# A change to a kernel

A Trainium2 kernel in Tile for eight cores. Each change is traced through the code before it is run; then its result is given, and at the end why.

## The inputs

From the reference program:

~~~python
D_MODEL = 1024
BATCH = 1
SEQ = 2048
DEPTH = 1
PLE_DIM = 256
MIX_WIDTH = D_MODEL
HEAD_DIM = 64
ATT_WIDTH = MIX_WIDTH // 2
N_ATT_HEADS = ATT_WIDTH // HEAD_DIM
SG_WIDTH = MIX_WIDTH - ATT_WIDTH
N_SG_GROUPS = 8
SG_GROUP_DIM = SG_WIDTH // N_SG_GROUPS
CHUNK = 128
Q_BLOCK = 128
D_FF = 4 * D_MODEL
IN_PROJ_WIDTH = 3 * ATT_WIDTH + N_ATT_HEADS + 2 * SG_WIDTH
EPS = 1e-6
kernel_name = "hybrid_fox_gmlp_sandwich_ple"
_drawn_inputs = setup_float32
def setup_float32(seed: int = 0) -> dict:
    key = jax.random.key(0)
    ks = jax.random.split(key, 24)
    n = jax.random.normal
    f32 = jnp.float32
    def gain(k, shape):
        return 1.0 + 0.05 * n(k, shape, f32)
    x = n(ks[0], (BATCH, SEQ, D_MODEL), f32)
    p = n(ks[1], (DEPTH, BATCH, SEQ, PLE_DIM), f32)
    w_in = n(ks[2], (DEPTH, D_MODEL, IN_PROJ_WIDTH), f32) * D_MODEL ** -0.5
    f_bias = (jnp.linspace(1.0, 5.0, N_ATT_HEADS, dtype=f32)[None, :]
              + 0.1 * n(ks[3], (DEPTH, N_ATT_HEADS), f32))
    sg_ln_g = gain(ks[4], (DEPTH, SG_WIDTH))
    sg_ln_b = 0.02 * n(ks[5], (DEPTH, SG_WIDTH), f32)
    sg_w = n(ks[6], (DEPTH, N_SG_GROUPS, CHUNK, CHUNK), f32) * CHUNK ** -0.5
    sg_b = 1.0 + 0.02 * n(ks[7], (DEPTH, N_SG_GROUPS, CHUNK), f32)
    att_out_g = gain(ks[8], (DEPTH, ATT_WIDTH))
    sg_out_g = gain(ks[9], (DEPTH, SG_WIDTH))
    w_out = n(ks[10], (DEPTH, MIX_WIDTH, D_MODEL), f32) * MIX_WIDTH ** -0.5
    pre_mix_g = gain(ks[11], (DEPTH, D_MODEL))
    post_mix_g = gain(ks[12], (DEPTH, D_MODEL))
    pre_ffn_g = gain(ks[13], (DEPTH, D_MODEL))
    post_ffn_g = gain(ks[14], (DEPTH, D_MODEL))
    w_ff1 = n(ks[15], (DEPTH, D_MODEL, D_FF), f32) * D_MODEL ** -0.5
    w_ff2 = n(ks[16], (DEPTH, D_FF, D_MODEL), f32) * D_FF ** -0.5
    ple_w = n(ks[17], (DEPTH, PLE_DIM, D_MODEL), f32) * PLE_DIM ** -0.5
    ple_gate_w = n(ks[18], (DEPTH, D_MODEL, D_MODEL), f32) * D_MODEL ** -0.5
    ple_gate_b = 0.02 * n(ks[19], (DEPTH, D_MODEL), f32)
    return {"x": x, "p": p, "w_in": w_in, "f_bias": f_bias,
            "sg_ln_g": sg_ln_g, "sg_ln_b": sg_ln_b, "sg_w": sg_w, "sg_b": sg_b,
            "att_out_g": att_out_g, "sg_out_g": sg_out_g, "w_out": w_out,
            "pre_mix_g": pre_mix_g, "post_mix_g": post_mix_g,
            "pre_ffn_g": pre_ffn_g, "post_ffn_g": post_ffn_g,
            "w_ff1": w_ff1, "w_ff2": w_ff2,
            "ple_w": ple_w, "ple_gate_w": ple_gate_w, "ple_gate_b": ple_gate_b}
def setup_float32(seed=0):
    import zlib
    import numpy as np
    out = dict(_drawn_inputs(seed))
    spreads = {}
    factors = {'sg_ln_g': 25.573, 'sg_ln_b': 59.997, 'sg_b': 45.445, 'ple_gate_b': 29.08}
    for name, (base, spread) in spreads.items():
        noise = np.random.default_rng([zlib.crc32(name.encode()), seed]).standard_normal(out[name].shape)
        drawn = base * np.exp(spread * noise) if base else spread * noise
        out[name] = __import__('jax').numpy.asarray(drawn.astype(out[name].dtype))
    for name, factor in factors.items():
        out[name] = (out[name] * factor).astype(out[name].dtype)
    return out
def setup_inputs():
    return {k: jnp.asarray(v).astype(jnp.bfloat16) for k, v in setup_float32(0).items()}
~~~

## The kernel

This version passes the check below. Parts that the changes do not touch are left out, as marked.

~~~python
import numpy as np
from concourse import bass, mybir
from concourse.libnrt import PhysicalAddress, get_dma_mask_from_physical, logical_to_physical_core_id
BF = mybir.dt.bfloat16
F32 = mybir.dt.float32
AF = mybir.ActivationFunctionType
ALU = mybir.AluOpType
AX = mybir.AxisListType
GROUP = [list(range(8))]
EPS = 1e-6
NORM_MAX = 192.0
DECAY_HI = 56.0
DECAY_LO = 25.0
def input_shard_spec():
    return {}
def kernel(tc, ins, outs):
    nc = tc.nc
    pool_cm = tc.sbuf_pool(name="sb", bufs=1)
    pool = pool_cm.__enter__()
    psum_cm = tc.psum_pool(name="ps", bufs=1)
    psum = psum_cm.__enter__()
    E = mybir.EngineType
    ms = tc.manual_schedule(engines={E.PE, E.Activation, E.SP, E.DVE, E.Pool})
    def T(name, shape, dt, off, bufs=1):
        return pool.tile(shape, dt, name=name, tag=name, offset=off, bufs=bufs)
    O_WOUT, O_FF1, O_GATE, O_PLEW, O_BC = 0, 16384, 81920, 98304, 102400
    O_MISC, O_X, O_PLEV, O_H, O_A, O_B = 110592, 115200, 119296, 123392, 131584, 172672
    wout = T("wout", [128, 8, 1024], BF, O_WOUT)
    wff1 = T("wff1", [128, 8, 4096], BF, O_FF1)
    plew = T("plew", [128, 2, 1024], BF, O_PLEW)
    pmg = T("pmg", [128, 1024], BF, O_BC)
    pfg = T("pfg", [128, 1024], BF, O_BC + 2048)
    gbb = T("gbb", [128, 1024], BF, O_BC + 4096)
    lng = T("lng", [128, 512], BF, O_BC + 6144)
    lnb = T("lnb", [128, 512], BF, O_BC + 7168)
    mo = [O_MISC]
    def M(name, shape, dt):
        n = int(np.prod(shape[1:])) * (2 if dt == BF else 4)
        n = (n + 31) // 32 * 32
        t = T(name, shape, dt, mo[0])
        mo[0] += n
        assert mo[0] <= O_X, mo[0]
        return t
    ident = M("ident", [128, 128], BF)
    tri = M("tri", [128, 128], F32)
    onesf = M("onesf", [128, 128], F32)
    halff = M("halff", [128, 128], F32)
    cols = M("cols", [128, 32], BF)
    fbias = M("fbias", [128, 8], BF)
    e0 = M("e0", [128, 128], BF)
    st = M("st", [128, 64], F32)
    x = T("x", [128, 2, 1024], BF, O_X)
    plev = T("plev", [128, 2, 1024], BF, O_PLEV)
    aT = T("aT", [128, 8, 256], BF, O_H)
    qk_send = T("qk_send", [128, 8, 256], BF, O_H + 4096)
    w_in = T("w_in", [128, 8, 2568], BF, O_A)
    G = O_GATE
    vf_send_f = T("vf_send", [128, 8, 68], F32, G)
    vf_send = vf_send_f[:].bitcast(BF)
    u_t = T("u_t", [128, 2, 512], BF, G + 2176)
    vg_t = T("vg_t", [128, 2, 512], BF, G + 4224)
# ... lines 62 to 68 left out
    vf_all_f = T("vf_all", [128, 8, 68], F32, O_B + 4096)
    vf_all = vf_all_f[:].bitcast(BF)
    qk2 = T("qk2", [128, 8, 256], BF, O_B + 6272)
    W = T("W", [128, 16, 16], F32, O_B + 10368)
    y_rcv = [T("y_rcv0", [128, 8, 64], BF, O_B + 11392), T("y_rcv1", [128, 8, 64], BF, O_B + 12416)]
    O_V = O_B + 13440
    vps, vo = [], O_V
    for b in range(16):
        if b == 14:
            vo = O_H + 4096
        vps.append(T("vp%d" % b, [128, b + 1, 65], BF, vo))
        vo += ((b + 1) * 130 + 31) // 32 * 32
    NP = 4
    O_P = O_V + 14016
    O_AS = O_P + 2048 * NP
    aTn = T("aTn", [128, 8, 256], BF, O_P)
    ms.__enter__()
    pid = nc.scalar.partition_id()
    loads = []
    def after(d, other):
        tc.add_manual_dep(d.ins, other.ins.name,
                          mybir.DependencyInfo(mybir.DependencyClass.Sync, mybir.DependencyReason.DATA),
                          reason="pace")
    def load(out, in_, lag=2, hold=None):
        d = nc.sync.dma_start(out=out, in_=in_)
        if len(loads) >= lag:
            after(d, loads[-lag])
        if hold is not None:
            after(d, hold)
        loads.append(d)
        return d
    win_src = ins["w_in"][0].rearrange("(k p) c -> p k c", p=128)
    def load_win(c0, c1, k0=0, k1=8, lag=2):
        load(w_in[:, k0:k1, c0:c1], win_src[:, k0:k1, c0:c1], lag=lag)
    for t in range(2):
        nc.scalar.dma_start(out=x[:, t, :], in_=ins["x"][0, bass.ds(pid * 128 + t * 1024, 128), :])
    rows1 = T("rows1", [8, 128], BF, O_V + 6400)
    rows2 = T("rows2", [24, 128], BF, O_V + 6656)
    nc.sync.dma_start(out=rows1[:], in_=ins["pre_mix_g"][0].rearrange("(k p) -> k p", p=128))
    load_win(1024, 1544, 0, 2)
    nc.sync.dma_start(out=fbias[:], in_=ins["f_bias"][0:1, :].broadcast_to([128, 8]))
    nc.sync.dma_start(out=rows2[0:8, :], in_=ins["pre_ffn_g"][0].rearrange("(k p) -> k p", p=128))
    nc.sync.dma_start(out=rows2[8:16, :], in_=ins["sg_b"][0])
    for k in (2, 4, 6):
        load_win(1024, 1544, k, k + 2, lag=9)
    nc.sync.dma_start(out=rows2[16:20, :], in_=ins["att_out_g"][0].rearrange("(k p) -> k p", p=128))
    nc.sync.dma_start(out=rows2[20:24, :], in_=ins["sg_out_g"][0].rearrange("(k p) -> k p", p=128))
    for c0 in (2056, 1544):
        for k2 in range(2):
            load_win(c0, c0 + 512, 4 * k2, 4 * k2 + 4, lag=3)
    load_win(0, 256, lag=3)
    load_win(512, 768, lag=3)
    nc.sync.dma_start(out=sgw[:], in_=ins["sg_w"][0].rearrange("g t s -> t g s"))
    for tl, nm, n in ((lng, "sg_ln_g", 512), (lnb, "sg_ln_b", 512)):
        nc.sync.dma_start(out=tl[:], in_=ins[nm][0:1, :].broadcast_to([128, n]))
    load_win(256, 512, lag=3)
    load_win(768, 1024, lag=3)
    p_t = T("p_t", [128, 2, 256], BF, O_P + 4096)
    pid_s = nc.sync.partition_id()
    for t in range(2):
        nc.sync.dma_start(out=p_t[:, t, :], in_=ins["p"][0, 0, bass.ds(pid_s * 128 + t * 1024, 128), :])
    load(plew[:], ins["ple_w"][0].rearrange("(k p) c -> p k c", p=128))
    wout_src = ins["w_out"][0].rearrange("(k p) c -> p k c", p=128)
    for c in (2, 3, 0, 1):
        load(wout[:, 2 * c:2 * c + 2, :], wout_src[:, 2 * c:2 * c + 2, :])
    load(pmg[:], ins["post_mix_g"][0:1, :].broadcast_to([128, 1024]))
    ff1_src = ins["w_ff1"][0].rearrange("(k p) c -> p k c", p=128)
    for c in range(2):
        load(wff1[:, :, c * 256:(c + 1) * 256], ff1_src[:, :, c * 256:(c + 1) * 256])
    nc.gpsimd.memset(ident[:], 0.0)
    nc.gpsimd.affine_select(out=ident[:], in_=ident[:], pattern=[[-1, 128]], compare_op=ALU.not_equal, fill=1.0, base=0, channel_multiplier=1)
    mhalf = st[:, 60:61]
    nc.gpsimd.memset(mhalf, -0.5)
    nc.gpsimd.memset(vf_send, 1.0)
    nc.gpsimd.memset(onesf[:], 1.0)
    def rstd(dst, src):
        nc.gpsimd.tensor_scalar(out=dst, in0=src, scalar1=EPS, scalar2=None, op0=ALU.add)
        nc.gpsimd.tensor_tensor(out=dst, in0=dst, in1=mhalf, op=ALU.pow)
    def psg(name):
        return psum.tile([128, 512], F32, name=name, tag="g", bufs=2)
    def psgb(name, k):
        return psum.tile([128, k, 128], BF, name=name, tag="g", bufs=2)
    def psS(name):
        return psum.tile([128, 2, 512], F32, name=name, tag="S", bufs=2)
    junk0 = T("junk0", [128, 1024], BF, O_V + 4096)
    rx = st[:, 2:4]
    zz = T("zz", [128, 512], BF, O_V + 9216)
    blk = M("blk", [128, 2], BF)
# ... lines 157 to 160 left out
    def warm(n):
        for i in range(n):
            nc.tensor.matmul(wm[:, 0, :], zz[:, 0:128], zz[:], start=True, stop=True)
    warm(8)
    pr = psum.tile([128, 8], BF, name="pr", tag="acc0", bufs=1)
# ... lines 166 to 186 left out
    pf = psum.tile([128, 2, 8], F32, name="pf", tag="acc0", bufs=1)
    fl = st[:, 16:32].rearrange("p (t h) -> p t h", t=2)
    fe = st[:, 32:48].rearrange("p (t h) -> p t h", t=2)
    def v_proj(t):
        pv = psg("pv")
        for k in range(8):
            nc.tensor.matmul(pv[:], aT[:, k, t * 128:(t + 1) * 128], w_in[:, k, 1024:1536], start=k == 0, stop=k == 7)
        return pv
    def v_evict(t, pv):
        nc.vector.tensor_scalar(out=vf_send[:, :, t * 66:t * 66 + 64], in0=pv[:].rearrange("p (h d) -> p h d", h=8),
                                scalar1=rx[:, t:t + 1], scalar2=None, op0=ALU.mult)
    rbc = T("rbc", [128, 256], F32, O_V + 7168)
    prb = psum.tile([128, 256], F32, name="prb", tag="acc1", bufs=1)
# ... lines 200 to 211 left out
    nc.scalar.activation(fe, fe, AF.Exp, scale=-1.0)
# ... lines 213 to 219 left out
    with tc.collective(replica_groups=GROUP, shared_outs=[vf_all_f[:]], sems=1, stream="vf") as cc:
        (recv,) = cc.sems
        cc.remote_dma_broadcast_einops(vf_all_f[:], vf_send_f[:], remote_sem=recv, rearrange="R p S t -> S p R t")
        cc.wait_inc(recv, 16, acquire=[vf_all_f[:]])
    for k2 in range(4):
        nc.vector.tensor_tensor(out=aTn[:, 2 * k2:2 * k2 + 2, :], in0=aT[:, 2 * k2:2 * k2 + 2, :], in1=rbc[:].unsqueeze(1).broadcast_to([128, 2, 256]), op=ALU.mult)
    def sg_weights():
        pr2 = psum.tile([128, 24], BF, name="pr2", tag="acc1", bufs=1)
        nc.tensor.transpose(pr2[:], rows2[:], ident[0:24, 0:24])
        nc.vector.tensor_copy(cols[:, 8:32], pr2[:])
        pw = psgb("pw", 8)
        for g in range(8):
            nc.tensor.transpose(pw[:, g, :], sgw[:, g, :], ident[:])
        nc.vector.tensor_copy(sgwT[:], pw[:])
        nc.gpsimd.affine_select(out=sgwT[:], in_=sgwT[:], pattern=[[0, 8], [1, 128]], compare_op=ALU.is_ge, fill=0.0, base=0, channel_multiplier=-1)
    def uv(c, dst, t):
        pu = psg("pu")
        for k in range(8):
            nc.tensor.matmul(pu[:], aT[:, k, t * 128:(t + 1) * 128], w_in[:, k, c:c + 512], start=k == 0, stop=k == 7)
        act = nc.scalar.activation(dst[:, t, :], pu[:], AF.Gelu_apprx_tanh, scale=rx[:, t:t + 1])
        return act
    bsts = [T("bst%d" % t, [128, 8], F32, O_V + 6144 + 64 * t) for t in range(2)]
    def ln_a(t):
        nc.vector.bn_stats(out=bsts[t][:, 0:6], in_=vg_t[:, t, :])
        nc.vector.bn_aggr(out=bsts[t][:, 6:8], in_=bsts[t][:, 0:6])
        rstd(bsts[t][:, 7:8], bsts[t][:, 7:8])
    def ln_b(t):
        bst = bsts[t]
        nc.vector.tensor_scalar(out=vg_t[:, t, :], in0=vg_t[:, t, :], scalar1=bst[:, 6:7], scalar2=bst[:, 7:8], op0=ALU.subtract, op1=ALU.mult)
        nc.vector.tensor_tensor(out=vg_t[:, t, :], in0=vg_t[:, t, :], in1=lng[:], op=ALU.mult)
        nc.vector.tensor_tensor(out=vg_t[:, t, :], in0=vg_t[:, t, :], in1=lnb[:], op=ALU.add)
    def sg_mix(t):
        pm = psg("pm")
        for g in range(8):
            nc.tensor.matmul(pm[:, g * 64:(g + 1) * 64], sgwT[:, g, :], vg_t[:, t, g * 64:(g + 1) * 64], start=True, stop=True)
        ys3 = ysg[:, t, :].rearrange("p (g d) -> p g d", g=8)
        nc.vector.tensor_tensor(out=ys3, in0=pm[:].rearrange("p (g d) -> p g d", g=8), in1=sgb.unsqueeze(2).broadcast_to([128, 8, 64]), op=ALU.add)
        nc.vector.tensor_tensor(out=ysg[:, t, :], in0=ysg[:, t, :], in1=u_t[:, t, :], op=ALU.mult)
        nc.scalar.activation(u_t[:, t, :], ysg[:, t, :], AF.Square, scale=float(512 ** -0.5), accum_out=st[:, 4 + t:5 + t])
        rstd(st[:, 6 + t:7 + t], st[:, 4 + t:5 + t])
    def sg_scale(t):
        nc.vector.tensor_scalar(out=ysg[:, t, :], in0=ysg[:, t, :], scalar1=st[:, 6 + t:7 + t], scalar2=None, op0=ALU.mult)
    pys = {}
    def sg_transpose_mm(t):
        pys[t] = psgb("py", 4)
        for k in range(4):
            nc.tensor.transpose(pys[t][:, k, :], ysg[:, t, k * 128:(k + 1) * 128], ident[:])
    def sg_transpose_ev(t):
        nc.vector.tensor_tensor(out=ysT[:, :, t * 128:(t + 1) * 128], in0=pys[t][:], in1=gsgo.unsqueeze(2).broadcast_to([128, 4, 128]), op=ALU.mult)
    pT = T("pT", [128, 2, 2, 128], BF, O_P + 5120)
    def ple_t(t):
        pp = psgb("pp", 2)
        for k in range(2):
            nc.tensor.transpose(pp[:, k, :], p_t[:, t, k * 128:(k + 1) * 128], ident[:])
        nc.vector.tensor_copy(pT[:, t, :, :], pp[:])
    def ple_m(t, big):
        for n in range(2):
            for k in range(2):
                nc.tensor.matmul(big[:, n, :], pT[:, t, k, :], plew[:, k, n * 512:(n + 1) * 512], start=k == 0, stop=k == 1)
        nc.scalar.copy(plev[:, t, :], big[:].rearrange("p a b -> p (a b)"))
    def qk_proj():
        for mt in range(4):
            for w in range(2):
                pq = psg("pq")
                for k in range(8):
                    nc.tensor.matmul(pq[:, 0:256], w_in[:, k, w * 512 + mt * 128:w * 512 + mt * 128 + 128], aTn[:, k, :], start=k == 0, stop=k == 7)
                for hh in range(2):
                    hs = slice(hh * 64, hh * 64 + 64)
                    eng = nc.vector.tensor_copy if w == 0 and mt != 2 else nc.scalar.copy
                    eng(qk_send[w * 64:w * 64 + 64, mt * 2 + hh, :], pq[hs, 0:256])
            yield mt
    cw = T("cw", [128, 5, 16], F32, O_AS + 1088)
    def cumulative():
        nc.vector.tensor_copy(cw[:, 0, :].rearrange("p (t r) -> p r t", t=2), vf_all_f[:, :, 66:68])
        pc = psum.tile([128, 3, 16], F32, name="pc", tag="acc0", bufs=1)
        for i, m in enumerate((tri, onesf, halff)):
            nc.tensor.matmul(pc[:, i, :], m[:], cw[:, 0, :], start=True, stop=True)
        nc.vector.tensor_copy(cw[:, 2:5, :], pc[:])
        nc.vector.tensor_tensor_scan(out=cw[:, 1, :], data0=cw[:, 3, :], data1=cw[:, 3, :], initial=0.0, op0=ALU.add, op1=ALU.bypass)
# ... lines 299 to 309 left out
    def flag_a(t):
        ts = slice(t * 128, (t + 1) * 128)
        nc.vector.tensor_tensor(out=sq[:, t, :, :], in0=qk_all[:, :, ts], in1=qk_all[:, :, ts], op=ALU.mult)
        pn = psum.tile([128, 16], F32, name="pn", tag="acc0", bufs=1) if t == 0 else psg("pn")
        for r in range(8):
            nc.tensor.matmul(pn[:, 2 * r:2 * r + 2], sq[:, t, r, :], blk[:], start=True, stop=True)
        return pn
    def flag_b(t, pn):
        nc.vector.tensor_reduce(out=fg[:, 2:3], in_=pn[:, 0:16], axis=AX.X, op=ALU.max)
        nc.vector.scalar_tensor_tensor(out=fg[:, 3:4], in0=fg[:, 2:3], scalar=NORM_MAX, in1=fg[:, 4 + t:5 + t], op0=ALU.is_le, op1=ALU.mult)
        pk = psum.tile([128, 1], F32, name="pk", tag="acc1", bufs=1) if t == 0 else psg("pk")
        nc.tensor.matmul(pk[:, 0:1], onesf[:], fg[:, 3:4], start=True, stop=True)
        return pk
    def flag_c(t, pk):
        if t == 0:
            nc.vector.tensor_scalar(out=fg[:, 0:1], in0=pk[:, 0:1], scalar1=127.5, scalar2=None, op0=ALU.is_ge)
        else:
            nc.vector.scalar_tensor_tensor(out=fg[:, 1:2], in0=pk[:, 0:1], scalar=127.5, in1=fg[:, 0:1], op0=ALU.is_ge, op1=ALU.mult)
        nc.vector.tensor_copy(fgi[:, t:t + 1], fg[:, t:t + 1])
    def make_vp(b):
        eng = nc.gpsimd if b >= 5 and b % 2 else nc.vector
        for t in range(2):
            n = min(8, b + 1 - 8 * t)
            if n > 0:
                eng.tensor_tensor(out=vps[b][:, 8 * t:8 * t + n, :], in0=vf_all[:, 0:n, t * 66:t * 66 + 65],
                                  in1=W[:, b, 8 * t:8 * t + n].unsqueeze(2).broadcast_to([128, n, 65]), op=ALU.mult)
# ... lines 336 to 347 left out
    with tc.collective(replica_groups=GROUP, shared_outs=[qk_all[:]], sems=1, stream="qk") as cc:
        (recv,) = cc.sems
        cc.remote_dma_broadcast_einops(qk_all[:], qk_send[:], remote_sem=recv, rearrange="R p S t -> S p R t")
        cc.wait_inc(recv, 16, acquire=[qk_all[:]])
    sg_mix(0)
    hold_qk = uv(1544, u_t, 1)
# ... lines 354 to 363 left out
    def qk_copies(t):
        ts = slice(t * 128, (t + 1) * 128)
        hi, lo = fg[64:128, t:t + 1], fg[0:64, t:t + 1]
        nc.vector.tensor_scalar(out=qk2[64:128, :, ts], in0=qk_all[0:64, :, ts], scalar1=lo, scalar2=None, op0=ALU.mult)
        d = nc.vector.tensor_scalar(out=qk2_ev[0:64, :, 0, ts], in0=qk_ev[64:128, :, 0, ts], scalar1=hi, scalar2=None, op0=ALU.mult)
        if t == 1:
            nc.vector.tensor_scalar(out=qk2_ev[0:64, :, 1, 0:128], in0=qk_ev[64:128, :, 0, 0:128], scalar1=hi, scalar2=None, op0=ALU.mult)
        return d
    def warm2(n):
        w2 = psg("w2")
        for i in range(n):
            nc.tensor.matmul(w2[:], ident[:], wout[:, 4 + i % 4, 0:512], start=True, stop=True)
# ... lines 376 to 393 left out
    def qk_exp(g, pr_):
# ... lines 395 to 400 left out
        S = psS("S")
# ... lines 402 to 405 left out
        P = T("P", [128, 2, 512], BF, O_P, bufs=NP)
# ... lines 407 to 413 left out
    def av(g, pr_, P, kb0, q0, warm_n=252):
        if pr_ == 0:
            groups[g] = [psum.tile([128, 512], F32, name="acc%d" % i, tag="acc%d" % i, bufs=1) for i in range(2)]
        acc = groups[g]
        for i in range(2):
            kb = kb0 + i
            for b in range(max(q0, kb), 4 * g + 4):
                o = (b - q0) * 128
                for hf in range(2):
                    ps_ = slice(64 * hf, 64 * hf + 64)
                    nc.tensor.matmul(acc[hf][:, (b - 4 * g) * 65:(b - 4 * g) * 65 + 65], P[ps_, i, o:o + 128], vps[b][ps_, kb, :],
                                     start=(kb == 0 and b == 4 * g), stop=(kb == 4 * g + 3), skip_group_check=True)
        if warm_n and pr_ != 2 * g + 1:
            for hf in range(2):
                ps_ = slice(64 * hf, 64 * hf + 64)
                nc.tensor.matmul(acc[hf][:, 260:260 + warm_n], ident[ps_, :], plev[ps_, 0, 0:warm_n], start=False, stop=True, skip_group_check=True)
        if pr_ == 2 * g + 1:
            asum = T("asum%d" % g, [128, 4, 65], F32, O_AS)
            nc.vector.tensor_copy(asum[:], acc[0][:, 0:260].rearrange("p (b d) -> p b d", b=4))
            nc.vector.tensor_tensor(out=asum[:], in0=asum[:], in1=acc[1][:, 0:260].rearrange("p (b d) -> p b d", b=4), op=ALU.add)
            rec = T("rec%d" % g, [128, 4], F32, O_AS + 1056)
            nc.vector.tensor_scalar(out=rec[:], in0=asum[:, :, 64], scalar1=1e-37, scalar2=None, op0=ALU.max)
            nc.vector.reciprocal(rec[:], rec[:])
            ys = y_send[g // 2]
            nc.vector.tensor_tensor(out=ys[:, (4 * g) % 8:(4 * g) % 8 + 4, :], in0=asum[:, :, 0:64], in1=rec[:].unsqueeze(2).broadcast_to([128, 4, 64]), op=ALU.mult)
    h = T("h", [128, 2, 1024], BF, O_H)
    cT = [T("cT0", [128, 8, 128], BF, O_PLEW), T("cT1", [128, 8, 128], BF, O_PLEW + 2048)]
    rh2 = st[:, 8:10]
    flags = {}
    def read_flags():
        for th in range(2):
            flags[th] = nc.values_load(fgi[0:1, th:th + 1], min_val=0, max_val=1, skip_runtime_bounds_check_because="a 0/1 flag")
    def exact(th, o_diag, o_tmp):
        nk = 8 * th + 8
        with tc.If(flags[th] < 1):
            sfx = str(th)
            offs = [o_tmp]
            def tmp(name, shape, dt):
                t_ = T(name + sfx, shape, dt, offs[0])
                offs[0] += int(np.prod(shape[1:])) * (2 if dt == BF else 4)
                return t_
            cd = T("cd" + sfx, [128, nk, 128], F32, o_diag)
            strip = tmp("strip", [128, 15, 128], BF)
            mk = tmp("mk", [128, 8, 128], BF)
            px = tmp("px", [128, 512], BF)
            pxT = tmp("pxT", [128, 4, 128], BF)
            qb = tmp("qb", [128, 128], BF)
            ax = tmp("ax", [128, 64], F32)
            mx = tmp("mx", [128, 16], F32)
            nc.vector.tensor_scalar(out=mx[:], in0=cw[:, 2, :], scalar1=-8.0, scalar2=None, op0=ALU.mult)
            nc.vector.tensor_tensor(out=cd[:], in0=ident[:].unsqueeze(1).broadcast_to([128, nk, 128]),
                                    in1=mx[:, 0:nk].unsqueeze(2).broadcast_to([128, nk, 128]), op=ALU.mult)
            nc.vector.memset(strip[:, 0:7, :], 0.0)
            nc.vector.memset(strip[:, 7:15, :], -1.0e30)
            nc.gpsimd.affine_select(out=strip[:, 7, :], in_=strip[:, 7, :], pattern=[[1, 128]], compare_op=ALU.is_gt, fill=0.0, base=0, channel_multiplier=-1)
            with tc.For_i(0, 8) as i:
                nc.vector.tensor_copy(qb[64:128, :], qk_all[0:64, bass.ds(i, 1), th * 128:(th + 1) * 128].rearrange("p a b -> p (a b)"))
                nc.vector.tensor_copy(mk[:], strip[:, bass.ds(7 - i, 8), :])
                def scores(c):
                    ps = psg("sx")
                    kb = 4 * c
                    nc.tensor.matmul(ps[:], qb[64:128, :], qk_all[64:128, kb % 8:kb % 8 + 4, (kb // 8) * 128:(kb // 8 + 1) * 128], start=True, stop=False)
                    if kb >= 8 * th:
                        nc.tensor.matmul(ps[:], ident[:], mk[:, kb - 8 * th:kb - 8 * th + 4, :], start=False, stop=False)
                    nc.tensor.matmul(ps[:], onesf[:], cd[:, kb:kb + 4, :], start=False, stop=True)
                    return ps
                for c in range(nk // 4):
                    nc.vector.tensor_reduce(out=mx[:, c:c + 1], in_=scores(c)[:], axis=AX.X, op=ALU.max)
                nc.vector.tensor_reduce(out=mx[:, 4:5], in_=mx[:, 0:nk // 4], axis=AX.X, op=ALU.max)
                nc.vector.tensor_scalar(out=mx[:, 4:5], in0=mx[:, 4:5], scalar1=-0.125, scalar2=None, op0=ALU.mult)
                for c in range(nk // 4):
                    ps = scores(c)
                    nc.scalar.activation(px[:], ps[:], AF.Exp, scale=0.125, bias=mx[:, 4:5], accum_out=mx[:, 8 + c:9 + c])
                    pt = psgb("ptx", 4)
                    for j in range(4):
                        nc.tensor.transpose(pt[:, j, :], px[:, j * 128:(j + 1) * 128], ident[:])
                    nc.vector.tensor_copy(pxT[:], pt[:])
                    pa = psg("pax")
                    for j in range(4):
                        kb = 4 * c + j
                        nc.tensor.matmul(pa[:, 0:64], pxT[:, j, :], vf_all[:, kb % 8, (kb // 8) * 66:(kb // 8) * 66 + 64], start=j == 0, stop=j == 3)
                    if c == 0:
                        nc.vector.tensor_copy(ax[:], pa[:, 0:64])
                    else:
                        nc.vector.tensor_tensor(out=ax[:], in0=ax[:], in1=pa[:, 0:64], op=ALU.add)
                nc.vector.tensor_reduce(out=mx[:, 5:6], in_=mx[:, 8:8 + nk // 4], axis=AX.X, op=ALU.add)
                nc.vector.reciprocal(mx[:, 5:6], mx[:, 5:6])
                nc.vector.tensor_scalar(out=y_send[th][:, bass.ds(i, 1), :].rearrange("p a b -> p (a b)"), in0=ax[:], scalar1=mx[:, 5:6], scalar2=None, op0=ALU.mult)
    def y_exchange(t):
        with tc.collective(replica_groups=GROUP, shared_outs=[y_rcv[t][:]], sems=1, stream="y%d" % t) as cc:
            (recv,) = cc.sems
            cc.remote_dma_broadcast_einops(y_rcv[t][:], y_send[t][:], remote_sem=recv, rearrange="R p S d -> S p R d")
            cc.wait_inc(recv, 16, acquire=[y_rcv[t][:]])
    class OutProj:
        def __init__(self, t, alloc_po, alloc_t):
            self.t, self.alloc_po, self.alloc_t = t, alloc_po, alloc_t
            sfx = str(t)
            self.tt = T("tt" + sfx, [128, 1024], BF, G + 2176)
            self.jk = T("jk" + sfx, [128, 1024], BF, G + 6272)
            self.yn = T("yn" + sfx, [128, 512], BF, G + 10368)
            self.yT = T("yT" + sfx, [128, 4, 128], BF, G + 11392)
            self.s = T("sp" + sfx, [128, 8], F32, O_AS + 1408 + 32 * t)
            self.po = {}
        def pre(self, n):
            t = self.t
            self.po[n] = self.alloc_po(n)
            for k in range(4):
                nc.tensor.matmul(self.po[n], ysT[:, k, t * 128:(t + 1) * 128], wout[:, 4 + k, n * 512:(n + 1) * 512], start=k == 0, stop=False)
        def norm_y(self):
            s = self.s
            yr = y_rcv[self.t][:].rearrange("p r d -> p (r d)")
            nc.scalar.activation(self.jk[:, 0:512], yr, AF.Square, scale=float(512 ** -0.5), accum_out=s[:, 0:1])
            rstd(s[:, 1:2], s[:, 0:1])
            nc.vector.tensor_scalar(out=self.yn[:], in0=yr, scalar1=s[:, 1:2], scalar2=None, op0=ALU.mult)
        def trans_y(self):
            py = self.alloc_t(0)
            for k in range(4):
                nc.tensor.transpose(py[:, k, :], self.yn[:, k * 128:(k + 1) * 128], ident[:])
            nc.vector.tensor_tensor(out=self.yT[:], in0=py[:], in1=gato.unsqueeze(2).broadcast_to([128, 4, 128]), op=ALU.mult)
        def post(self, n):
            for k in range(4):
                nc.tensor.matmul(self.po[n], self.yT[:, k, :], wout[:, k, n * 512:(n + 1) * 512], start=False, stop=k == 3)
            nc.scalar.activation(self.jk[:, n * 512:(n + 1) * 512], self.po[n], AF.Square, scale=1.0 / 32.0, accum_out=self.s[:, 2 + n:3 + n])
        def resid(self):
            s, t = self.s, self.t
            nc.vector.tensor_tensor(out=s[:, 4:5], in0=s[:, 2:3], in1=s[:, 3:4], op=ALU.add)
            rstd(s[:, 4:5], s[:, 4:5])
            for n in range(2):
                sl = slice(n * 512, (n + 1) * 512)
                nc.vector.scalar_tensor_tensor(out=self.tt[:, sl], in0=self.po[n], scalar=s[:, 4:5], in1=pmg[:, sl], op0=ALU.mult, op1=ALU.mult)
                nc.vector.tensor_tensor(out=h[:, t, sl], in0=self.tt[:, sl], in1=x[:, t, sl], op=ALU.add)
        def trans_h(self, n):
            pt = self.alloc_t(n)
            for k in range(4):
                nc.tensor.transpose(pt[:, k, :], h[:, self.t, n * 512 + k * 128:n * 512 + (k + 1) * 128], ident[:])
            nc.vector.tensor_tensor(out=cT[self.t][:, 4 * n:4 * n + 4, :], in0=pt[:], in1=gffn[:, 4 * n:4 * n + 4].unsqueeze(2).broadcast_to([128, 4, 128]), op=ALU.mult)
        def scale_h(self):
            s, r = self.s, rh2[:, self.t:self.t + 1]
            nc.scalar.activation(self.jk[:], h[:, self.t, :], AF.Square, scale=1.0 / 32.0, accum_out=s[:, 5:6])
            nc.vector.tensor_scalar(out=r, in0=s[:, 5:6], scalar1=EPS, scalar2=None, op0=ALU.add)
            nc.vector.reciprocal(r, r)
            nc.vector.tensor_scalar(out=rsc[:, self.t:self.t + 1], in0=r, scalar1=1.0 / 32.0, scalar2=None, op0=ALU.mult)
    rsc = st[:, 10:12]
    def acc_t(name, i):
        return psum.tile([128, 4, 128], BF, name=name, tag="acc%d" % i, bufs=1)
    wff2a = T("wff2a", [128, 16, 1024], BF, O_A)
    ff2_src = ins["w_ff2"][0].rearrange("(k p) c -> p k c", p=128)
    for c in range(8):
        load(wff2a[:, 2 * c:2 * c + 2, :], ff2_src[:, 2 * c:2 * c + 2, :])
    pairs = [(g, i) for g in range(4) for i in range(2 * g + 2)]
    prev = None
    op0 = OutProj(0, lambda n: psg("po")[:], lambda n: psgb("pt", 4))
    VF = lambda b: (lambda: make_vp(b))
    fills = {
        0: [lambda: fl1.append(flag_a(1)), VF(4)],
        1: [lambda: fl1.append(flag_b(1, fl1[0])), lambda: sg_transpose_ev(0), lambda: sg_scale(1), VF(6), lambda: flag_c(1, fl1[1])],
        2: [lambda: qk_copies(1), lambda: sg_transpose_mm(1)],
        3: [lambda: sg_transpose_ev(1), read_flags, VF(9)],
        4: [VF(8)],
        5: [VF(10), VF(11)],
        7: [VF(13)],
        8: [lambda: op0.pre(0), VF(12)],
        9: [VF(15)],
        10: [VF(14)],
        13: [op0.norm_y],
        14: [op0.trans_y],
        15: [lambda: op0.pre(1)],
        16: [lambda: op0.post(0)],
        17: [lambda: op0.post(1)],
        18: [op0.resid],
    }
    fl1 = []
    done = []
    for n in range(len(pairs) + 2):
        if n < len(pairs):
            done.append(pairs[n] + qk_exp(*pairs[n]))
        if n >= 2:
            av(*done[n - 2])
            if done[n - 2][:2] == (1, 3):
                exact(0, O_H, G + 2176)
                y_exchange(0)
        for f in fills.get(n, ()):
            f()
    exact(1, O_P, O_V)
    y_exchange(1)
    ps1 = psS("po1")
    op1 = OutProj(1, lambda n: ps1[:, n, :], lambda n: acc_t("pt1", n))
    op1.pre(0)
    op1.pre(1)
    op0.trans_h(0)
    op0.trans_h(1)
    hT = [T("hT0", [128, 32, 128], BF, O_A + 32768), T("hT1", [128, 32, 128], BF, O_WOUT)]
    def ff1(t):
        for f4 in range(8):
            pf1 = psg("pf1")
            for f in range(4):
                for k in range(8):
                    c = (f4 * 4 + f) * 128
                    nc.tensor.matmul(pf1[:, f * 128:(f + 1) * 128], wff1[:, k, c:c + 128], cT[t][:, k, :], start=k == 0, stop=k == 7)
            rl = T("rl%d" % t, [128, 512], BF, O_B + 33024 + 2048 * t, bufs=2)
            nc.scalar.activation(rl[:], pf1[:], AF.Relu)
            nc.vector.tensor_tensor(out=hT[t][:, f4 * 4:f4 * 4 + 4, :].rearrange("p a b -> p (a b)"), in0=rl[:], in1=rl[:], op=ALU.mult)
            yield f4
    for i in ff1(0):
        if i == 1:
            op0.scale_h()
            op1.norm_y()
        if i == 2:
            op1.trans_y()
        if i == 3:
            op1.post(0)
            op1.post(1)
            op1.resid()
        if i == 5:
            op1.trans_h(0)
        if i == 6:
            op1.trans_h(1)
            op1.scale_h()
    for _ in ff1(1):
        pass
    wff2b = T("wff2b", [128, 16, 1024], BF, O_B)
    for c in range(8):
        load(wff2b[:, 2 * c:2 * c + 2, :], ff2_src[:, 16 + 2 * c:18 + 2 * c, :])
    gate = T("gate", [128, 8, 1024], BF, O_GATE)
    gate_src = ins["ple_gate_w"][0].rearrange("(k p) c -> p k c", p=128)
    for c in range(4):
        load(gate[:, 2 * c:2 * c + 2, :], gate_src[:, 2 * c:2 * c + 2, :])
    F = O_FF1
    rcv = T("rcv", [128, 4, 8, 512], BF, F)
    gT = [T("gT0", [128, 8, 128], BF, F + 32768), T("gT1", [128, 8, 128], BF, F + 34816)]
    ob = [T("ob0", [128, 1024], BF, F + 36864), T("ob1", [128, 1024], BF, F + 38912)]
    hbt = [T("hb%d" % t, [128, 1024], BF, F + 41216 + 6144 + 8192 * t) for t in range(2)]
    def ff2_mm(t, n, pf2):
        for k in range(32):
            w = wff2a[:, k, n * 512:(n + 1) * 512] if k < 16 else wff2b[:, k - 16, n * 512:(n + 1) * 512]
            nc.tensor.matmul(pf2[:, n, :], hT[t][:, k, :], w, start=k == 0, stop=k == 31)
        s = sfs[t]
        nc.scalar.activation(jks[t][:, n * 512:(n + 1) * 512], pf2[:, n, :], AF.Square, scale=rsc[:, t:t + 1], accum_out=s[:, n:n + 1])
    sfs = [T("sf%d" % t, [128, 8], F32, F + 40960 + 32 * t) for t in range(2)]
    jks = [T("jf%d" % t, [128, 1024], BF, F + 41216 + 8192 * t) for t in range(2)]
    tfs = [T("tf%d" % t, [128, 1024], BF, F + 41216 + 2048 + 8192 * t) for t in range(2)]
    def ff2_post(t, pf2):
        s, tt, hb = sfs[t], tfs[t], hbt[t]
        nc.vector.tensor_tensor(out=s[:, 2:3], in0=s[:, 0:1], in1=s[:, 1:2], op=ALU.add)
        rstd(s[:, 2:3], s[:, 2:3])
        nc.gpsimd.tensor_tensor(out=s[:, 2:3], in0=s[:, 2:3], in1=rh2[:, t:t + 1], op=ALU.mult)
        for n in range(2):
            sl = slice(n * 512, (n + 1) * 512)
            nc.vector.scalar_tensor_tensor(out=tt[:, sl], in0=pf2[:, n, :], scalar=s[:, 2:3], in1=pfg[:, sl], op0=ALU.mult, op1=ALU.mult)
            nc.vector.tensor_tensor(out=hb[:, sl], in0=tt[:, sl], in1=h[:, t, sl], op=ALU.add)
    def gate_tr(t):
        pt = psgb("pt", 8)
        for k in range(8):
            nc.tensor.transpose(pt[:, k, :], hbt[t][:, k * 128:(k + 1) * 128], ident[:])
        nc.vector.tensor_copy(gT[t][:], pt[:])
    def gate_out(t, n):
        sl = slice(n * 512, (n + 1) * 512)
        pg = psg("pg")
        nc.tensor.matmul(pg[:], e0[:], gbb[:, sl], start=True, stop=False)
        for k in range(8):
            nc.tensor.matmul(pg[:], gT[t][:, k, :], gate[:, k, sl], start=False, stop=k == 7)
        sg = T("sg%d%d" % (t, n), [128, 512], BF, F + 57728 + 1024 * n)
        nc.scalar.activation(sg[:], pg[:], AF.Sigmoid)
        nc.vector.tensor_tensor(out=sg[:], in0=sg[:], in1=plev[:, t, sl], op=ALU.mult)
        nc.vector.tensor_tensor(out=ob[t][:, sl], in0=sg[:], in1=hbt[t][:, sl], op=ALU.add)
        gather(t, n, ob[t][:, sl])
    def gather(t, n, src):
        q = 2 * t + n
        with tc.collective(replica_groups=GROUP, shared_outs=[rcv[:, q, :, :]], sems=1, stream="o%d" % q) as cc:
            (recv,) = cc.sems
            for arm in tc.SwitchCoreId([E.Pool, E.SP], n=256):
                me = arm.logical % 8
                phys = [logical_to_physical_core_id((arm.logical - me + r) % 128, arm.node_id_4, trn_type="TRN2") for r in range(8)]
                dst = phys[0]
                if me == 0:
                    total = sum(bin(get_dma_mask_from_physical(phys[r], dst)).count("1") for r in range(1, 8))
                    orow = outs[0][0, t * 1024:(t + 1) * 1024, n * 512:(n + 1) * 512].rearrange("(r p) c -> p r c", r=8)
                    nc.sync.dma_start(out=orow[:, 0, :], in_=src)
                    cc.wait_entry_barrier(synchronizes=[rcv[:, q, :, :]])
                    cc.wait_inc(recv, total, acquire=[rcv[:, q, :, :]])
                    nc.sync.dma_start(out=orow[:, 1:8, :], in_=rcv[:, q, 1:8, :])
                else:
                    pa = PhysicalAddress.from_phys(dst, node_id=arm.node_id_4)
                    cc.remote_dma(rcv[:, q, me, :], src, remote_sem=recv, pid=pa.pnc, routing_id=pa.rid,
                                  dma_engine_mask=get_dma_mask_from_physical(phys[me], dst))
    pf2_0 = psS("pf2")
    ff2_mm(0, 0, pf2_0)
    ff2_mm(0, 1, pf2_0)
    ff2_post(0, pf2_0)
    pf2_1 = psS("pf2")
    ff2_mm(1, 0, pf2_1)
    gate_tr(0)
    gate_out(0, 0)
    ff2_mm(1, 1, pf2_1)
    ff2_post(1, pf2_1)
    gate_out(0, 1)
    gate_tr(1)
    gate_out(1, 0)
    gate_out(1, 1)
    ms.__exit__(None, None, None)
    psum_cm.__exit__(None, None, None)
    pool_cm.__exit__(None, None, None)
~~~

## The check

Each version is built for the chip and then run in the instruction-level simulator with its race detector on. The run must end, and the outputs must be finite and agree with the reference within bounds. A version can fail by a data race, a semaphore race, a deadlock, NaN or inf, wrong values, a read of memory that it has not written, or a refusal by the build. The simulator fills memory that was never written with NaN and refuses most reads of bytes that still belong to an earlier tile. Tile gives a tile its slot at its first write; tiles of one tag take their slots in the order in which the code first writes them, while other ready work may be reordered; a deadlock over slots is found when the kernel is built.

## Change 1, to the kernel above

~~~diff
--- before.py
+++ after.py
@@ -49,6 +49,8 @@
     fbias = M("fbias", [128, 8], BF)
     e0 = M("e0", [128, 128], BF)
     st = M("st", [128, 64], F32)
+    p_t = M("p_t", [128, 2, 256], BF)
+    pT = M("pT", [128, 2, 2, 128], BF)
     x = T("x", [128, 2, 1024], BF, O_X)
     plev = T("plev", [128, 2, 1024], BF, O_PLEV)
     aT = T("aT", [128, 8, 256], BF, O_H)
@@ -75,7 +77,7 @@
     vps, vo = [], O_V
     for b in range(16):
         if b == 14:
-            vo = O_H + 4096
+            vo = O_A + 32768
         vps.append(T("vp%d" % b, [128, b + 1, 65], BF, vo))
         vo += ((b + 1) * 130 + 31) // 32 * 32
     NP = 4
@@ -123,7 +125,6 @@
         nc.sync.dma_start(out=tl[:], in_=ins[nm][0:1, :].broadcast_to([128, n]))
     load_win(256, 512, lag=3)
     load_win(768, 1024, lag=3)
-    p_t = T("p_t", [128, 2, 256], BF, O_P + 4096)
     pid_s = nc.sync.partition_id()
     for t in range(2):
         nc.sync.dma_start(out=p_t[:, t, :], in_=ins["p"][0, 0, bass.ds(pid_s * 128 + t * 1024, 128), :])
@@ -266,7 +267,6 @@
             nc.tensor.transpose(pys[t][:, k, :], ysg[:, t, k * 128:(k + 1) * 128], ident[:])
     def sg_transpose_ev(t):
         nc.vector.tensor_tensor(out=ysT[:, :, t * 128:(t + 1) * 128], in0=pys[t][:], in1=gsgo.unsqueeze(2).broadcast_to([128, 4, 128]), op=ALU.mult)
-    pT = T("pT", [128, 2, 2, 128], BF, O_P + 5120)
     def ple_t(t):
         pp = psgb("pp", 2)
         for k in range(2):
@@ -437,7 +437,7 @@
             ys = y_send[g // 2]
             nc.vector.tensor_tensor(out=ys[:, (4 * g) % 8:(4 * g) % 8 + 4, :], in0=asum[:, :, 0:64], in1=rec[:].unsqueeze(2).broadcast_to([128, 4, 64]), op=ALU.mult)
     h = T("h", [128, 2, 1024], BF, O_H)
-    cT = [T("cT0", [128, 8, 128], BF, O_PLEW), T("cT1", [128, 8, 128], BF, O_PLEW + 2048)]
+    cT = [T("cT0", [128, 8, 128], BF, O_H + 4096), T("cT1", [128, 8, 128], BF, O_H + 6144)]
     rh2 = st[:, 8:10]
     flags = {}
     def read_flags():
@@ -509,7 +509,7 @@
             self.t, self.alloc_po, self.alloc_t = t, alloc_po, alloc_t
             sfx = str(t)
             self.tt = T("tt" + sfx, [128, 1024], BF, G + 2176)
-            self.jk = T("jk" + sfx, [128, 1024], BF, G + 6272)
+            self.jk = T("jk" + sfx, [128, 1024], BF, G + 6272 - 2048 * t)
             self.yn = T("yn" + sfx, [128, 512], BF, G + 10368)
             self.yT = T("yT" + sfx, [128, 4, 128], BF, G + 11392)
             self.s = T("sp" + sfx, [128, 8], F32, O_AS + 1408 + 32 * t)
@@ -551,9 +551,11 @@
             s, r = self.s, rh2[:, self.t:self.t + 1]
             nc.scalar.activation(self.jk[:], h[:, self.t, :], AF.Square, scale=1.0 / 32.0, accum_out=s[:, 5:6])
             nc.vector.tensor_scalar(out=r, in0=s[:, 5:6], scalar1=EPS, scalar2=None, op0=ALU.add)
+            nc.vector.tensor_tensor(out=rm2[:, self.t:self.t + 1], in0=r, in1=r, op=ALU.mult)
             nc.vector.reciprocal(r, r)
             nc.vector.tensor_scalar(out=rsc[:, self.t:self.t + 1], in0=r, scalar1=1.0 / 32.0, scalar2=None, op0=ALU.mult)
     rsc = st[:, 10:12]
+    rm2 = st[:, 12:14]
     def acc_t(name, i):
         return psum.tile([128, 4, 128], BF, name=name, tag="acc%d" % i, bufs=1)
     wff2a = T("wff2a", [128, 16, 1024], BF, O_A)
@@ -596,8 +598,7 @@
             f()
     exact(1, O_P, O_V)
     y_exchange(1)
-    ps1 = psS("po1")
-    op1 = OutProj(1, lambda n: ps1[:, n, :], lambda n: acc_t("pt1", n))
+    op1 = OutProj(1, lambda n: psS("po1")[:, 0, :], lambda n: acc_t("pt1", n))
     op1.pre(0)
     op1.pre(1)
     op0.trans_h(0)
@@ -616,17 +617,16 @@
             yield f4
     for i in ff1(0):
         if i == 1:
+            op1.norm_y()
             op0.scale_h()
-            op1.norm_y()
         if i == 2:
             op1.trans_y()
         if i == 3:
             op1.post(0)
             op1.post(1)
             op1.resid()
-        if i == 5:
+        if i == 6:
             op1.trans_h(0)
-        if i == 6:
             op1.trans_h(1)
             op1.scale_h()
     for _ in ff1(1):
@@ -639,77 +639,97 @@
     for c in range(4):
         load(gate[:, 2 * c:2 * c + 2, :], gate_src[:, 2 * c:2 * c + 2, :])
     F = O_FF1
-    rcv = T("rcv", [128, 4, 8, 512], BF, F)
+    rcv = T("rcv", [128, 2, 8, 1024], BF, F)
     gT = [T("gT0", [128, 8, 128], BF, F + 32768), T("gT1", [128, 8, 128], BF, F + 34816)]
     ob = [T("ob0", [128, 1024], BF, F + 36864), T("ob1", [128, 1024], BF, F + 38912)]
     hbt = [T("hb%d" % t, [128, 1024], BF, F + 41216 + 6144 + 8192 * t) for t in range(2)]
+    sfs = [T("sf%d" % t, [128, 8], F32, F + 40960 + 32 * t) for t in range(2)]
+    jks = [T("jf%d" % t, [128, 1024], BF, F + 41216 + 8192 * t) for t in range(2)]
+    tfs = [T("tf%d" % t, [128, 1024], BF, F + 41216 + 2048 + 8192 * t) for t in range(2)]
     def ff2_mm(t, n, pf2):
         for k in range(32):
             w = wff2a[:, k, n * 512:(n + 1) * 512] if k < 16 else wff2b[:, k - 16, n * 512:(n + 1) * 512]
-            nc.tensor.matmul(pf2[:, n, :], hT[t][:, k, :], w, start=k == 0, stop=k == 31)
+            nc.tensor.matmul(pf2, hT[t][:, k, :], w, start=k == 0, stop=k == 31)
         s = sfs[t]
-        nc.scalar.activation(jks[t][:, n * 512:(n + 1) * 512], pf2[:, n, :], AF.Square, scale=rsc[:, t:t + 1], accum_out=s[:, n:n + 1])
-    sfs = [T("sf%d" % t, [128, 8], F32, F + 40960 + 32 * t) for t in range(2)]
-    jks = [T("jf%d" % t, [128, 1024], BF, F + 41216 + 8192 * t) for t in range(2)]
-    tfs = [T("tf%d" % t, [128, 1024], BF, F + 41216 + 2048 + 8192 * t) for t in range(2)]
+        nc.scalar.activation(jks[t][:, n * 512:(n + 1) * 512], pf2, AF.Square, scale=rsc[:, t:t + 1], accum_out=s[:, n:n + 1])
+        if n == 0:
+            nc.gpsimd.tensor_scalar(out=s[:, 0:1], in0=s[:, 0:1], scalar1=EPS, scalar2=None, op0=ALU.add)
     def ff2_post(t, pf2):
         s, tt, hb = sfs[t], tfs[t], hbt[t]
-        nc.vector.tensor_tensor(out=s[:, 2:3], in0=s[:, 0:1], in1=s[:, 1:2], op=ALU.add)
-        rstd(s[:, 2:3], s[:, 2:3])
-        nc.gpsimd.tensor_tensor(out=s[:, 2:3], in0=s[:, 2:3], in1=rh2[:, t:t + 1], op=ALU.mult)
+        nc.gpsimd.tensor_scalar(out=s[:, 2:3], in0=s[:, 1:2], scalar1=s[:, 0:1], scalar2=rm2[:, t:t + 1], op0=ALU.add, op1=ALU.mult)
+        nc.gpsimd.tensor_tensor(out=s[:, 2:3], in0=s[:, 2:3], in1=mhalf, op=ALU.pow)
         for n in range(2):
             sl = slice(n * 512, (n + 1) * 512)
-            nc.vector.scalar_tensor_tensor(out=tt[:, sl], in0=pf2[:, n, :], scalar=s[:, 2:3], in1=pfg[:, sl], op0=ALU.mult, op1=ALU.mult)
+            nc.vector.scalar_tensor_tensor(out=tt[:, sl], in0=pf2[n], scalar=s[:, 2:3], in1=pfg[:, sl], op0=ALU.mult, op1=ALU.mult)
             nc.vector.tensor_tensor(out=hb[:, sl], in0=tt[:, sl], in1=h[:, t, sl], op=ALU.add)
     def gate_tr(t):
-        pt = psgb("pt", 8)
+        for n in range(2):
+            pt = acc_t("ptg", n)
+            for k in range(4):
+                nc.tensor.transpose(pt[:, k, :], hbt[t][:, (4 * n + k) * 128:(4 * n + k + 1) * 128], ident[:])
+            nc.scalar.copy(gT[t][:, 4 * n:4 * n + 4, :], pt[:])
+    def gate_bias(n, pg):
+        nc.tensor.matmul(pg, e0[:], gbb[:, n * 512:(n + 1) * 512], start=True, stop=False)
+    def gate_mm(t, n, pg):
         for k in range(8):
-            nc.tensor.transpose(pt[:, k, :], hbt[t][:, k * 128:(k + 1) * 128], ident[:])
-        nc.vector.tensor_copy(gT[t][:], pt[:])
-    def gate_out(t, n):
-        sl = slice(n * 512, (n + 1) * 512)
-        pg = psg("pg")
-        nc.tensor.matmul(pg[:], e0[:], gbb[:, sl], start=True, stop=False)
-        for k in range(8):
-            nc.tensor.matmul(pg[:], gT[t][:, k, :], gate[:, k, sl], start=False, stop=k == 7)
+            nc.tensor.matmul(pg, gT[t][:, k, :], gate[:, k, n * 512:(n + 1) * 512], start=False, stop=k == 7)
+    def gate_out(t, n, pg, c0=0, c1=512):
+        sl = slice(n * 512 + c0, n * 512 + c1)
         sg = T("sg%d%d" % (t, n), [128, 512], BF, F + 57728 + 1024 * n)
-        nc.scalar.activation(sg[:], pg[:], AF.Sigmoid)
-        nc.vector.tensor_tensor(out=sg[:], in0=sg[:], in1=plev[:, t, sl], op=ALU.mult)
-        nc.vector.tensor_tensor(out=ob[t][:, sl], in0=sg[:], in1=hbt[t][:, sl], op=ALU.add)
-        gather(t, n, ob[t][:, sl])
-    def gather(t, n, src):
-        q = 2 * t + n
-        with tc.collective(replica_groups=GROUP, shared_outs=[rcv[:, q, :, :]], sems=1, stream="o%d" % q) as cc:
-            (recv,) = cc.sems
-            for arm in tc.SwitchCoreId([E.Pool, E.SP], n=256):
-                me = arm.logical % 8
-                phys = [logical_to_physical_core_id((arm.logical - me + r) % 128, arm.node_id_4, trn_type="TRN2") for r in range(8)]
-                dst = phys[0]
+        nc.scalar.activation(sg[:, c0:c1], pg[:, c0:c1], AF.Sigmoid)
+        nc.vector.tensor_tensor(out=sg[:, c0:c1], in0=sg[:, c0:c1], in1=plev[:, t, sl], op=ALU.mult)
+        nc.vector.tensor_tensor(out=ob[t][:, sl], in0=sg[:, c0:c1], in1=hbt[t][:, sl], op=ALU.add)
+    def gather(cc, pieces):
+        for arm in tc.SwitchCoreId([E.Pool, E.SP], n=256):
+            me = arm.logical % 8
+            phys = [logical_to_physical_core_id((arm.logical - me + r) % 128, arm.node_id_4, trn_type="TRN2") for r in range(8)]
+            dst = phys[0]
+            if me == 0:
+                total = sum(bin(get_dma_mask_from_physical(phys[r], dst)).count("1") for r in range(1, 8))
+                cc.wait_entry_barrier(synchronizes=[rcv[:]])
+            else:
+                pa = PhysicalAddress.from_phys(dst, node_id=arm.node_id_4)
+            for sem, t, c0, c1 in pieces:
+                src = ob[t][:, c0:c1]
+                land = rcv[:, t, :, c0:c1]
                 if me == 0:
-                    total = sum(bin(get_dma_mask_from_physical(phys[r], dst)).count("1") for r in range(1, 8))
-                    orow = outs[0][0, t * 1024:(t + 1) * 1024, n * 512:(n + 1) * 512].rearrange("(r p) c -> p r c", r=8)
+                    orow = outs[0][0, t * 1024:(t + 1) * 1024, c0:c1].rearrange("(r p) c -> p r c", r=8)
                     nc.sync.dma_start(out=orow[:, 0, :], in_=src)
-                    cc.wait_entry_barrier(synchronizes=[rcv[:, q, :, :]])
-                    cc.wait_inc(recv, total, acquire=[rcv[:, q, :, :]])
-                    nc.sync.dma_start(out=orow[:, 1:8, :], in_=rcv[:, q, 1:8, :])
+                    cc.wait_inc(sem, total, acquire=[land])
+                    nc.sync.dma_start(out=orow[:, 1:8, :], in_=land[:, 1:8, :])
                 else:
-                    pa = PhysicalAddress.from_phys(dst, node_id=arm.node_id_4)
-                    cc.remote_dma(rcv[:, q, me, :], src, remote_sem=recv, pid=pa.pnc, routing_id=pa.rid,
+                    cc.remote_dma(land[:, me, :], src, remote_sem=sem, pid=pa.pnc, routing_id=pa.rid,
                                   dma_engine_mask=get_dma_mask_from_physical(phys[me], dst))
-    pf2_0 = psS("pf2")
-    ff2_mm(0, 0, pf2_0)
-    ff2_mm(0, 1, pf2_0)
-    ff2_post(0, pf2_0)
-    pf2_1 = psS("pf2")
-    ff2_mm(1, 0, pf2_1)
-    gate_tr(0)
-    gate_out(0, 0)
-    ff2_mm(1, 1, pf2_1)
-    ff2_post(1, pf2_1)
-    gate_out(0, 1)
-    gate_tr(1)
-    gate_out(1, 0)
-    gate_out(1, 1)
+    with tc.collective(replica_groups=GROUP, shared_outs=[rcv[:]], sems=5, stream="out") as cc:
+        pf2_0 = [psum.tile([128, 512], F32, name="pf2", tag="acc%d" % n, bufs=1)[:] for n in range(2)]
+        pf2_1 = [psS("pf2")[:, 0, :] for n in range(2)]
+        ff2_mm(0, 0, pf2_0[0])
+        ff2_mm(0, 1, pf2_0[1])
+        ff2_post(0, pf2_0)
+        ff2_mm(1, 0, pf2_1[0])
+        gate_tr(0)
+        pg = psg("pg")[:]
+        gate_bias(0, pg)
+        gate_mm(0, 0, pg)
+        gate_out(0, 0, pg)
+        gather(cc, [(cc.sems[0], 0, 0, 512)])
+        ff2_mm(1, 1, pf2_1[1])
+        ff2_post(1, pf2_1)
+        pg = psg("pg")[:]
+        gate_bias(1, pg)
+        gate_mm(0, 1, pg)
+        gate_out(0, 1, pg)
+        gather(cc, [(cc.sems[1], 0, 512, 1024)])
+        pg1 = [psg("pg")[:] for n in range(2)]
+        gate_bias(0, pg1[0])
+        gate_bias(1, pg1[1])
+        gate_tr(1)
+        gate_mm(1, 0, pg1[0])
+        gate_out(1, 0, pg1[0])
+        gate_mm(1, 1, pg1[1])
+        gate_out(1, 1, pg1[1], 0, 256)
+        gate_out(1, 1, pg1[1], 256, 512)
+        gather(cc, [(cc.sems[2], 1, 0, 512), (cc.sems[3], 1, 512, 768), (cc.sems[4], 1, 768, 1024)])
     ms.__exit__(None, None, None)
     psum_cm.__exit__(None, None, None)
     pool_cm.__exit__(None, None, None)
~~~

### Trace

1. The diff, in order.
   - `p_t`, `pT`: moved from O_P+4096 and O_P+5120 into the MISC bump area.
   - `vp14`, `vp15`: moved from O_H+4096 to O_A+32768.
   - `cT`: moved from O_PLEW to O_H+4096 and O_H+6144.
   - `jk1`: moved down to G+4224.
   - `rm2`: new, st columns 12:14, written in `scale_h`.
   - `op1.po`: two S tiles, half used, instead of one.
   - ff1 loop: `op1.norm_y` goes before `op0.scale_h`, and `trans_h(0)` moves to i==6.
   - `rcv`: reshaped to [128,2,8,1024].
   - `ff2_mm`/`ff2_post`: take per-bank APs, with new norm arithmetic on Pool.
   - `gate_tr`: uses tags acc0/acc1 and ScalarE copies. Gate code is split into bias, mm and out.
   - `gather`: one collective with five semaphores and three `SwitchCoreId` blocks.

2. MISC bytes: ident 256, tri, onesf and halff 1536, cols 64, fbias 32, e0 256, st 256, which is 2400. Adding p_t 1024 and pT 1024 gives 4448, and `blk` brings it to 4480. The limit is 115200 − 110592 = 4608. Left-out lines may call `M`; 128 bytes remain for them. What is printed fits. `p_t` is written by its two DMAs before `ple_t` reads it, and `pT` is written by the copy in `ple_t` before `ple_m`.

3. Does vp14 trample anything live? O_A+32768 = 164352. vp14 takes 1952 bytes and vp15 2080, ending at 168384. `w_in` spans O_A to O_A+41088, so the bytes are its k=6 tail and k=7 head. The last printed reader of w_in is `uv(1544, u_t, 1)`, traced before the pair loop; VF(15) runs at n=9 and VF(14) at n=10. The first write needs w_in released, and no w_in read follows in the printed code. `wff2a` ends exactly at O_A+32768. `hT0` starts there and is first written in `ff1(0)`, after the loop has traced every `av` with g=3. No circular wait: vp14's readers do not depend on hT0.

4. cT0 occupies O_H+4096 to +6144, and cT1 +6144 to +8192 = O_A. `h` covers O_H to +4096, and `cd0` (8·128·4 = 4096) the same. The former owner `qk_send` is last read by the qk broadcast. cT0 is first written in `op0.trans_h(0)` after the loop, and with vp14 gone nothing printed lies there between. plew's bytes merely stay its own.

5. jk1: G+4224 to 6272, between tt (2176 to 4224) and jk0 (6272 to 8320). Earlier owners are vg_t and strip0/mk0 of `exact(0)`, all traced before. Does swapping `norm_y` with `scale_h` lose a producer? `norm_y` reads y_rcv[1], acquired by `y_exchange(1)`. `op0.scale_h` reads h half 0, written by `op0.resid` at n=18. Its results r, rsc and rm2 are first needed in ff2. Separate jk bytes remove the old ordering need. Moving `trans_h(0)` to i==6 keeps it after `op1.resid` at i==3 and before `ff1(1)`.

6. PSUM banks: g 2, S 2×2, acc0 1, acc1 1, total 8. `op1.pre(0)` and `pre(1)` take both S slots. All score tiles precede them, and the next S user is `pf2_1`, after `op1.resid` has read both po. pf2_0 uses acc0 and acc1 after pt1's last copies. `ptg` takes acc0 and acc1 after `ff2_post(0)` has been traced. pf2_1 takes the two S slots. Each matmul output is one 2 KiB bank.

7. The g tag late on: pg(0,0), pg(0,1), then two pg1. `gate_bias(0, pg1[0])` needs pg(0,0) drained; its sigmoid is traced earlier and depends on no later PE work. `gate_bias(1, pg1[1])` needs pg(0,1) drained, likewise traced. `gate_tr(1)` comes between and uses acc banks, so the open groups in g keep their own bits; the Trainium skill's PSUM page says `first_mm` clears only its own bank. Each group starts with `start=True` and ends at k==7.

8. Norm algebra. `scale_h` now has r = ms+eps, rm2 = r², then r becomes its reciprocal q. Old: (s0+s1+eps)^-0.5·q. New: ((s1+(s0+eps))·rm2)^-0.5 = (…)^-0.5·q, since rm2 = 1/q² and q > 0. Equal. rm2 is written before the `reciprocal` overwrites r; Tile orders the same-engine reuse. EPS is added once, only for n==0, after ACT's accum write to column 0. Both tensor_scalar pointers are fp32 [128,1] in SBUF, so Pool touches no PSUM. Does st 12:14 collide? Printed columns use 2:12, 16:48 and 60; an early left-out use would be ordered before.

9. Gate copies: `nc.scalar.copy` reads PSUM bf16 and writes SBUF, which the PSUM page allows. For t=1, n=0, gT1[:, 0:4] comes from hb columns 0 to 511; for n=1, [:, 4:8] from 512 to 1023. All eight blocks are written before `gate_mm`.

10. The two halves of `gate_out(1, 1)`: c0=0, c1=256 gives sl 512:768; 256:512 gives 768:1024. Each call allocates a fresh `sg11` with bufs=1. Would the second read the first half unwritten? It writes sg[:, 256:512] and reads only those. The first sg11 is released by its ob add, traced earlier. No circle.

11. Gather pieces cover (t0, 0:512), (t0, 512:1024), (t1, 0:512), (t1, 512:768), (t1, 768:1024): every output column once. `land` is [128,8,w]; senders write slot `me`, and core 0 stores 1:8 plus its own `ob` as slot 0. Row r·128+p within t·1024 matches the pid rows. `pa` is set only in the nonzero arm, where it is used; `total` likewise in arm 0.

12. Can different increments meet one wait? The semaphores are sems[0] to [4], one per piece, each awaited for `total` from seven senders. That total sums the mask bits for the same pairs the senders use. Piece size does not enter it, and no two pieces share a semaphore. Rcv pieces are disjoint, so a late sender cannot write bytes already stored.

13. Does one collective deadlock? rcv keeps its 32768 bytes over wff1, whose last read is in `ff1(1)`, before the block. Senders depend on local compute and core 0's readiness; core 0's SP waits in piece order 0 to 4, which is the senders' order. Core 0 now calls `wait_entry_barrier` three times in one collective. If that wait were consumed, the second would hang. The printed code does not show whether the wait consumes; nothing printed clears the ready count between calls, and the Trainium skill does not say. It remains the open risk.

14. Weighing: byte moves, banks, algebra and indices all close. The riskiest new access is the landing in `rcv` under a shared collective, closed by `cc.wait_inc(sem, total, acquire=[land])` with its own semaphore per piece. The remaining doubt is the repeated barrier and compute inside the collective block. The forecast is a pass.

Verdict before the run: it passes the check (chance of passing: 74 in 100).

### Result

The version passed the check.

## Why change 1 passed

A near version deadlocked:

~~~text
concourse.bass_interp.DeadlockException: Deadlock detected!
Tile wff2b_2042 (needed by I-2043, InstDMACopy from kernel.py::95) is waiting for a slot of tag 'wff2b' (without tag= or offset=, a tile's tag is its name) of pool 'sb' (bufs=1); live tiles on the bytes of that tag's free slots: y_rcv1_139.
Tile jk1_1389 (needed by I-1489, InstActivation from kernel.py::525) is waiting for a slot of tag 'jk1' (without tag= or offset=, a tile's tag is its name) of pool 'sb' (bufs=1); live tiles on the bytes of that tag's free slots: jk0_628.
If tiles on the same bytes must be live at the same time, give one of them other bytes, for example with offset= or a larger ring window.
[cut]
~~~

From that version to this one:

~~~diff
--- before.py
+++ after.py
@@ -510,5 +510,5 @@
             sfx = str(t)
             self.tt = T("tt" + sfx, [128, 1024], BF, G + 2176)
-            self.jk = T("jk" + sfx, [128, 1024], BF, G + 6272)
+            self.jk = T("jk" + sfx, [128, 1024], BF, G + 6272 - 2048 * t)
             self.yn = T("yn" + sfx, [128, 512], BF, G + 10368)
             self.yT = T("yT" + sfx, [128, 4, 128], BF, G + 11392)
~~~

The change easiest to break is the swap in the ff1 loop: `op1.norm_y()` now comes before `op0.scale_h()`. `norm_y` of op1 first writes jk1. `scale_h` of op0 still writes jk0, through `nc.scalar.activation(self.jk[:], h[:, self.t, :], ...)`, so jk0 stays live past that point. Both are ScalarE activations.

In the near version both tiles sat at G+6272. jk1 could not take its slot until jk0 was released, and jk0's last access came later in the code's order, behind the blocked activation. The message names that pair: jk1 waits and jk0 is live on the bytes. The blocked InstActivation is at line 525; counted on from the hunk's first line, 510, that is the Square in `norm_y`, which also reads `y_rcv[1]`. That explains the other line, where wff2b waits on y_rcv1: wff2b spans O_B to O_B+32768, over y_rcv1 at O_B+12416.

The line that prevents this is `G + 6272 - 2048 * t`. jk1 occupies G+4224 to G+6272, jk0 G+6272 to G+8320, and both tt tiles end at G+4224. In the kernel before the change the two shared bytes safely because `op0.scale_h()` came first.

The rule comes from the message and the stated check: a tile takes its slot at first write, once the live tile on those bytes is released.

The trace in hindsight. The forecast was right. Step 5 decided it: it set the two jk ranges side by side and said "Separate jk bytes remove the old ordering need". It did not spell out the cycle that shared bytes would give, and step 14 ranked the landing in `rcv` as riskier. One detail is false and harmless: step 5 lists r among the results needed in ff2, but after the change `ff2_post` reads `rm2` instead of `rh2`, so r is read only inside `scale_h`. The MISC total of 4480 against 4608, the vp14 and vp15 end at 168384 and the eight banks recount correctly. Step 13's open doubt, three `wait_entry_barrier` calls in one collective, is settled for the simulator by the pass; a chip was not run. Step 2 (left-out `M` calls), step 3 (last reader of `w_in`) and step 8 (st columns 12:14) rested partly on left-out lines.

To carry over. When a change swaps two calls whose scratch tiles share bytes, check that the tile already live has its last access before the other's first write; otherwise confirm that their byte ranges are disjoint.
